# A change to a kernel

A Trainium2 kernel in raw Bass. Each change is traced through the code before it is run; then its result is given, and at the end why.

## The inputs

From the reference program:

~~~python
D_MODEL = 1024
BATCH = 1
SEQ = 512
DEPTH = 1
DEC_BATCH = 8
DEC_SEQ = 4
PAST_LEN = 4096
PAGE_SIZE = 128
S5_WIDTH = D_MODEL // 2
S5_GROUP = 16
S5_GROUPS = S5_WIDTH // S5_GROUP
S5_STATE = 64
CONV_WIDTH = D_MODEL // 2
CONV_K = 31
N_MEM = 256
XA_HEADS = 4
XA_HEAD_DIM = D_MODEL // 8
XA_WIDTH = XA_HEADS * XA_HEAD_DIM
N_BRANCH = 3
IN_WIDTH = S5_WIDTH + 2 * CONV_WIDTH + XA_WIDTH + N_BRANCH * D_MODEL
PEER_HEADS = 8
PEER_NKEYS = 128
PEER_N_EXPERTS = PEER_NKEYS * PEER_NKEYS
PEER_KEY_DIM = D_MODEL // 4
PEER_HALF = PEER_KEY_DIM // 2
PEER_TOPK = 16
PEER_BLOCK = 256
RMS_EPS = 1e-6
LN_EPS = 1e-5
kernel_name = 'hybrid_s5_conformer_memxattn_peer_step'
~~~

The reference program's inputs, by name, type and shape:

~~~text
x_prompt: float32 [1, 512, 1024]
x_sample: float32 [8, 4, 1024]
mem_prompt: float32 [1, 256, 1024]
state_ssm_re: float32 [1, 8, 32, 64]
state_ssm_im: float32 [1, 8, 32, 64]
state_conv: float32 [1, 8, 30, 512]
cache_mem_k: float32 [1, 8, 256, 4, 128]
cache_mem_v: float32 [1, 8, 256, 4, 128]
norm1_g: float32 [1, 1024]
w_in: float32 [1, 1024, 5120]
b_in: float32 [1, 5120]
s5_log_dt: float32 [1, 32]
s5_a_re: float32 [1, 32, 64]
s5_a_im: float32 [1, 32, 64]
s5_b_re: float32 [1, 32, 64, 16]
s5_b_im: float32 [1, 32, 64, 16]
s5_c_re: float32 [1, 32, 16, 64]
s5_c_im: float32 [1, 32, 16, 64]
s5_d: float32 [1, 32, 16]
s5_glu_w: float32 [1, 512, 512]
s5_glu_b: float32 [1, 512]
w_s5_proj: float32 [1, 512, 1024]
conv_dw_w: float32 [1, 31, 512]
conv_dw_b: float32 [1, 512]
conv_ln_g: float32 [1, 512]
conv_ln_b: float32 [1, 512]
w_conv_proj: float32 [1, 512, 1024]
mem_norm_g: float32 [1, 1024]
w_mem_k: float32 [1, 1024, 512]
w_mem_v: float32 [1, 1024, 512]
w_xa_proj: float32 [1, 512, 1024]
w_out: float32 [1, 1024, 1024]
norm2_g: float32 [1, 1024]
peer_w_q: float32 [1, 1024, 2048]
peer_sub_keys: float32 [1, 2, 128, 128]
peer_u: float32 [1, 16384, 1024]
peer_v: float32 [1, 16384, 1024]
final_norm_g: float32 [1024]
~~~

## The kernel

This version passes the check below. Parts that the changes do not touch are left out, as marked.

~~~python
from contextlib import ExitStack
import concourse.bass as bass
from concourse import mybir
F32 = mybir.dt.float32
I32 = mybir.dt.int32
U32 = mybir.dt.uint32
ALU = mybir.AluOpType
ACT = mybir.ActivationFunctionType
AX = mybir.AxisListType
P = 128
D = 1024
KD = D // P
HALF = 512 // P
SEQ, NB, NT = 512, 8, 4
TOK = SEQ + NB * NT
HT = TOK // 2
G, N, CG = 32, 64, 16
L = 8
NC = SEQ // L
TAPS = 31
PAD = TAPS - 1
ARUN = PAD + SEQ
SRUN = PAD + NT
AIN = ARUN + NB * SRUN
HEADS = 4
MEM = 256
PH = 8
TOPK = 16
TILES = SEQ // P
RMS_EPS, LN_EPS = 1e-6, 1e-5
PI = 3.141592653589793
TWO_PI_HI = 6.28125
TWO_PI_LO = 2 * PI - TWO_PI_HI
NEG = -3.0e38
RING = 8
# ... lines 36 to 40 left out
N_CONST = _at
N_S5 = 3 * G + 4 * G * CG
JOBS = (["ssm", "ssx"] + [f"k{c}" for c in range(4)] + ["v"]
# ... lines 44 to 52 left out
LOOP_JOBS = 12
JOB_NUMBER = {n: i for i, n in enumerate(JOBS)}
GATE0 = len(JOBS)
_after = _after_jobs = GATE0 + 4 * LOOP_JOBS
TAIL = [f"o{c}" for c in range(8)] + ["ss2"] + [f"{a}{t}" for t in range(5) for a in ("xt", "ht")]
for _i, _n in enumerate(TAIL):
    JOB_NUMBER[_n] = _after + _i
JOB = {n: (i % 4, i // 4) for n, i in JOB_NUMBER.items()}
ROUTE0 = _after + len(TAIL)
LOADS = ([f"k{c}" for c in range(4)] + [f"v{c}" for c in range(4)]
         + [f"{a}{c}" for c in range(4) for a in ("ag", "ai")]
         + [f"u{c}" for c in range(4)] + [f"q{c}" for c in range(4)] + [f"glu{c}" for c in range(4)])
WS = 6
LOAD = {n: (i % WS, i // WS) for i, n in enumerate(LOADS)}
# ... lines 67 to 71 left out
LOADED_BEFORE = {n: JOB_NUMBER["v" if LOADS[i - WS][0] == "v" else LOADS[i - WS]]
# ... lines 73 to 75 left out
def hybrid_step(nc, a, o):
    ctx = ExitStack()
    with ctx:
        def sem(name):
            return ctx.enter_context(nc.semaphore(name))
        arena = ctx.enter_context(nc.sbuf_tensor("arena", [P, 52992], F32))
        pairs = [ctx.enter_context(nc.psum_tensor(f"pair{i}", [P, 2, 512], F32)) for i in range(4)]
        ubuf = nc.dram_tensor("ubuf", [G * CG, TOK], F32, kind="Internal").ap()
        ybuf = nc.dram_tensor("ybuf", [G * CG, TOK], F32, kind="Internal").ap()
        def at(start, *shape):
            n = 1
            for x in shape:
                n *= x
            v = arena[:, start:start + n]
            names = "abcd"[:len(shape)]
            if len(shape) > 1:
                v = v.rearrange(f"p ({' '.join(names)}) -> p {' '.join(names)}",
                                **{x: s for x, s in zip(names[1:], shape[1:])})
            return v
        wring = at(0, WS, 1024)
        nT = at(6144, KD, TOK)
        R = 10496
        Tm = at(R, G, P)
        zz = at(R, HALF, TOK)
        ET = at(R + 4096, G, 192)
        xsq = at(R + 4096, KD, TOK)
        merged = at(R + 4096, KD, TOK)
        CL = at(R + 10240, G, L, CG)
        zg = at(R + 10240, HALF, TOK)
        Epad = at(R + 14336, G, 15, CG)
        Z = at(R + 14336, 2, G, NC + 1)
        Y = at(R + 14336 + 4160, G, NC)
        Ys = at(R + 14336 + 4160 + 2048, G, NB)
        h2T = at(R + 14336, KD, TOK)
        U = at(R + 22016, G, NC)
# ... lines 111 to 121 left out
        PT = at(R + 35256, HEADS, 2, P)
# ... lines 123 to 133 left out
        ST = at(R + 39864, 2, P)
# ... lines 135 to 140 left out
        SM = C0 + N_CONST + 2 * P
# ... lines 142 to 148 left out
        xbT = at(6144, KD, 5 * P)
        h2 = at(11264, 5, D)
        uring = at(16384, RING, D)
        vring = at(24576, RING, D)
# ... lines 153 to 155 left out
        sw = at(33792, 2, P)
        sc = at(34080, 5 * PH, 2, P)
        xb = at(44320, 5, D)
        expert = at(49440, 5 * PH, TOPK).bitcast(U32)
        gate = at(50080, 5 * PH, TOPK)
        Q0 = 50720
        dots = at(Q0, 2, TOPK)
# ... lines 163 to 170 left out
        iota16 = at(Q0 + 228, TOPK)
        qbuf = at(4096, 2, 5 * P)
        cand = at(5376, 16, 16)
        eq = at(5632, 16, 16)
        tv = at(5888, 2, TOPK)
        tif = at(5920, 2, TOPK)
        tiu = at(5952, 2, TOPK).bitcast(U32)
        cv = at(5984, TOPK)
        ciu = at(6000, TOPK).bitcast(U32)
        hlu = at(6016, 2, TOPK).bitcast(U32)
        hlf = at(6048, 2, TOPK)
        i12 = at(6080, 2, TOPK)
        ce = at(6112, TOPK)
        xbcur = at(6144, D)
        acc = at(7168, D)
        ytile = at(8192, D)
        gf = at(9216, D)
        def c(name, i=0, n=1):
            s = COLS[name][0] + i
            return const[:, s:s + n]
        consts_in, s5_in, x_in, mem_in, h0_in = (sem(n) for n in ("consts_in", "s5_in", "x_in", "mem_in", "h0_in"))
        w_in = [sem(f"w_in{i}") for i in range(WS)]
        full = [sem(f"full{i}") for i in range(4)]
        free = [sem(f"free{i}") for i in range(4)]
        made = sem("made")
        pool_step, dve_step, conv_step, scan_step, route_step = (sem(n) for n in (
            "pool_step", "dve_step", "conv_step", "scan_step", "route_step"))
        msq_ok, xsq_ok, rms_ok, m_ok, n_ok = (sem(n) for n in ("msq_ok", "xsq_ok", "rms_ok", "m_ok", "n_ok"))
        epad_ok, s5_scan_in = sem("epad_ok"), sem("s5_functions_ok")
        ain_zero, ain_ok, conv_out, mem_out, state_out = (sem(n) for n in (
            "ain_history_in", "ain_ok", "conv_out", "mem_out", "state_out"))
        us_zero, ubuf_ok, u_ok, scan_ok, ybuf_ok, y_in = (sem(n) for n in (
            "us_zero", "ubuf_ok", "u_in_chunks", "scan_ok", "ybuf_ok", "y_in"))
        max_ok, p_ok = sem("max_ok"), sem("p_ok")
        cin = [sem(f"cache_in{i}") for i in range(3)]
        c_used = [sem(f"cache_used{i}") for i in range(3)]
        zz_ok, zg_ok, lnx_ok, lsq_ok, lr_ok, cact_ok = (sem(n) for n in (
            "zz_ok", "zg_ok", "lnx_ok", "lsq_ok", "lr_ok", "cact_ok"))
        merged_ok, x2_in, h2sq_ok, h2r_ok, xbT_ok, gf_in, iota_ok = (sem(n) for n in (
            "merged_ok", "x2_in", "h2sq_ok", "h2r_ok", "xbT_ok", "gf_in", "iota_ok"))
        routed, cdiff, cexp, xload = (sem(n) for n in ("routed", "cdiff", "cexp", "xload"))
        u_in = [sem(f"u_in{i}") for i in range(RING)]
        v_in = [sem(f"v_in{i}") for i in range(RING)]
        u_used, v_used, gel_ok, w_ok, idxv_ok, diag_ok = (sem(n) for n in (
            "u_used", "v_used", "gel_ok", "w_ok", "idxv_ok", "diag_ok"))
        slot_free = sem("slot_free")
        vsum_used, acc_ok, fsq_ok, fms_ok, frt_ok, yt_ok, yt_out = (sem(n) for n in (
            "vsum_used", "acc_ok", "fsq_ok", "fms_ok", "frt_ok", "yt_ok", "yt_out"))
        block = ctx.enter_context(nc.Block())
        def pair(name):
            return pairs[JOB[name][0]]
        def filled(eng, name):
            p, n = JOB[name]
            eng.wait_ge(full[p], n + 1)
            return pairs[p]
        def emptied(eng, name):
            p, n = JOB[name]
            eng.wait_ge(free[p], n + 1)
        def drained(name):
            return free[JOB[name][0]]
        def flat(p, n=TOK):
            return p.rearrange("p a b -> p (a b)")[:, 0:n]
        def two(p):
            return p[:, :, 0:HT]
        def halves(v):
            return v.rearrange("p (a b) -> p a b", a=2)
        def utq(j):
            v = ut[:, j, :]
            return (v[:, 0:SEQ].rearrange("p (j c) -> p j c", j=L),
                    v[:, SEQ:].rearrange("p (t b) -> p t b", t=NT))
        def finish_act(act, t, rows):
            act.wait_ge(acc_ok, t + 1)
            if t:
                act.wait_ge(yt_out, 16 * t)
            act.activation(ytile[0:rows, :], acc[0:rows, :], ACT.Square, accum_out=fss[0:rows, :]).then_inc(fsq_ok, 1)
            act.wait_ge(fms_ok, t + 1)
            act.activation(frs[0:rows, :], frs[0:rows, :], ACT.Sqrt).then_inc(frt_ok, 1)
        @block.sync
        def _(sp):
            sp.dma_start(s5p, a["s5_pack"]).then_inc(s5_in, 16)
            sp.dma_start(memT, a["mem_t"]).then_inc(mem_in, 16)
            sp.dma_start(const, a["consts"]).then_inc(consts_in, 16)
            sp.dma_start(nT, a["x_t"]).then_inc(x_in, 16)
            def load(name, src, k=KD):
                s, n = LOAD[name]
                if n:
                    before = LOADED_BEFORE[name]
                    sp.wait_ge(full[before % 4], before // 4 + 1)
                sp.dma_start(wring[:, s, 0:k * P], src).then_inc(w_in[s], 16)
            for j in range(4):
                load(f"k{j}", a["w_mem_k"][j])
            for j in range(4):
                load(f"v{j}", a["w_mem_v"][j])
            sp.dma_start(h0.rearrange("p a b c -> p (a b c)"), a["h0"]).then_inc(h0_in, 16)
# ... lines 265 to 311 left out
            for t in range(TILES + 1):
                sp.wait_ge(yt_ok, t + 1)
                rows = P if t < TILES else NB * NT
                sp.dma_start(o["y"][t * P:t * P + rows, :], ytile[0:rows, :]).then_inc(yt_out, 16)
            sp.wait_ge(yt_out, 16 * (TILES + 1))
            sp.wait_ge(conv_out, 16 * (1 + HALF))
            sp.wait_ge(mem_out, 32)
            sp.wait_ge(state_out, 32)
        def loads_before_route(s):
            return (WROUTE0 - s + WS - 1) // WS
        @block.gpsimd
        def _(pool):
# ... lines 324 to 378 left out
            pool.iota(iota16.bitcast(I32), pattern=[[1, TOPK]], base=0, channel_multiplier=0).then_inc(iota_ok, 1)
            def gather_u(n, par):
                pool.wait_ge(routed, n + 1)
                for j in range(TOPK):
                    first = isinstance(n, int) and n == 0 and j < RING
                    if not first:
                        pool.wait_ge(u_used, TOPK * n + (j - RING + 1))
                        pool.sem_inc(slot_free, 1)
                    pool.indirect_dma_start(uring[:, j % RING, :], None, a["peer_u"],
                                            bass.IndirectOffsetOnAxis(ap=idx_u[:, par, j:j + 1], axis=0)
                                            ).then_inc(u_in[j % RING], 16)
            def gather_v(n, par):
                pool.wait_ge(idxv_ok, n + 1)
                for j in range(TOPK):
                    first = isinstance(n, int) and n == 0 and j < RING
                    if not first:
                        pool.wait_ge(v_used, TOPK * n + (j - RING + 1))
                        pool.sem_inc(slot_free, 1)
                    pool.indirect_dma_start(vring[:, j % RING, :], None, a["peer_v"],
                                            bass.IndirectOffsetOnAxis(ap=idx_v[:, par, j:j + 1], axis=0)
                                            ).then_inc(v_in[j % RING], 16)
            gather_u(0, 0)
# ... lines 401 to 408 left out
            with pool.Fori(5, 16) as i:
                gather_u(2 * i, 0)
                gather_v(2 * i - PH, 0)
                gather_u(2 * i + 1, 1)
                gather_v(2 * i + 1 - PH, 1)
            with pool.Fori(12, 16) as i:
                gather_v(2 * i, 0)
                gather_v(2 * i + 1, 1)
            n = TOPK * TILES * PH
            pool.wait_ge(routed, TILES * PH + 3)
            for j in range(32):
                pool.wait_ge(u_used, n + j - RING + 1)
# ... lines 421 to 429 left out
        def _(pe):
            def begin(name):
                p, n = JOB[name]
                if n:
                    pe.wait_ge(free[p], n)
                return pairs[p]
            def loaded(name):
                s, n = LOAD[name]
                pe.wait_ge(w_in[s], 16 * (n + 1))
                return wring[:, s, :].rearrange("p (k m) -> p k m", m=P)
            def product(ps, w, rhs, k, step=True):
                for j in range(k):
                    for h in range(2):
                        mm = pe.matmul(ps[:, h, 0:HT], w[:, j, :], rhs[:, j, h * HT:(h + 1) * HT],
                                       start=(j == 0), stop=(j == k - 1))
                return mm
            def weighted(name, rhs, k=KD):
                w = loaded(name)
                ps = begin(name)
                product(ps, w, rhs, k).then_inc(full[JOB[name][0]], 1)
# ... lines 450 to 485 left out
            for b in range(4):
                ps = flat(begin(f"T{b}"), 1024).rearrange("p (g i o) -> p g i o", g=8, i=L)
                for g in range(8):
                    for i in range(L):
                        mm = pe.matmul(ps[:, g, i, :], Epad[:, 8 * b + g, L - 1 - i:2 * L - 1 - i, :],
                                       s5C[:, 8 * b + g, :], start=True, stop=True)
                mm.then_inc(full[JOB[f"T{b}"][0]], 1)
                ps = flat(begin(f"ET{b}"), 1024).rearrange("p (g n) -> p g n", g=8)
                for g in range(8):
                    mm = pe.transpose(ps[:, g, :], Epad[:, 8 * b + g, 0:L, :].rearrange("p s i -> p (s i)"), ident)
# ... lines 496 to 499 left out
            for e in range(2):
                for h in range(2):
                    ps = flat(begin(f"z{e}{h}"), 1024).rearrange("p (g n) -> p g n", g=16)
                    for g in range(16):
                        mm = pe.matmul(ps[:, g, :], ET[:, 16 * h + g, 64 * e:64 * e + P], U[:, 16 * h + g, :],
# ... lines 505 to 508 left out
            def scores(t):
                if t == 0:
                    for n in ("q0", "q1", "q2", "q3", "k0", "k1", "k2", "k3", "v"):
                        emptied(pe, n)
                ps = flat(begin(f"as{t}"), 1024).rearrange("p (h m) -> p h m", h=HEADS)
                for h in range(HEADS):
                    mm = pe.matmul(ps[:, h, :], qT[:, h, t * P:(t + 1) * P], kT[:, h, :], start=True, stop=True)
                mm.then_inc(full[JOB[f"as{t}"][0]], 1)
            def turn(t):
                pe.wait_ge(p_ok, t + 1)
                ps = flat(begin(f"at{t}"), 1024).rearrange("p (h c m) -> p h c m", h=HEADS, c=2)
                for h in range(HEADS):
                    for m in range(2):
                        mm = pe.transpose(ps[:, h, m, :], Pm[:, h, m * P:(m + 1) * P], ident)
                mm.then_inc(full[JOB[f"at{t}"][0]], 1)
            def values(t):
                emptied(pe, f"at{t}")
                ps = begin(f"ao{t}")
                for h in range(HEADS):
                    for m in range(2):
                        mm = pe.matmul(ps[:, 0, h * P:(h + 1) * P], vm[:, m, h * P:(h + 1) * P], PT[:, h, m, :],
                                       start=(m == 0), stop=(m == 1))
                mm.then_inc(full[JOB[f"ao{t}"][0]], 1)
# ... lines 532 to 578 left out
            for h in range(2):
                ps = flat(begin(f"y{h}"), 1024).rearrange("p (g n) -> p g n", g=16)
                for g in range(16):
                    gg = 16 * h + g
                    pe.matmul(ps[:, g, :], Tm[:, gg, :], U[:, gg, :], start=True, stop=False)
                    mm = pe.matmul(ps[:, g, :], CL[:, gg, :, :].rearrange("p i o -> p (i o)"), Z[:, 0, gg, 0:NC],
                                   start=False, stop=True)
                mm.then_inc(full[JOB[f"y{h}"][0]], 1)
            ps = begin("ys")
            pe.wait_ge(h0_in, 16)
            for g in range(G):
                pe.matmul(ps[:, 0, NB * g:NB * (g + 1)], Tm[:, g, :], Us[:, g, :], start=True, stop=False)
                mm = pe.matmul(ps[:, 0, NB * g:NB * (g + 1)], CL[:, g, :, :].rearrange("p i o -> p (i o)"),
                               h0[:, 0, g, :], start=False, stop=True)
            mm.then_inc(full[JOB["ys"][0]], 1)
            ps = begin("zs")
# ... lines 595 to 615 left out
            with pe.Fori(0, 4) as i:
                for r in range(2):
                    for b in range(6):
# ... lines 619 to 622 left out
                        w = wring[:, s, :].rearrange("p (k m) -> p k m", m=P)
                        mm = product(pairs[p], w, nT if b < 3 else (zg, cact, qT)[b - 3], KD if b < 3 else HALF)
                        mm.then_inc(full[p], 1)
            pe.wait_ge(merged_ok, 2 * KD)
            for j in range(8):
                weighted(f"o{j}", merged)
            ps = begin("ss2")
            for k in range(KD):
                pe.wait_ge(h2sq_ok, k + 1)
                for h in range(2):
                    mm = pe.matmul(ps[:, h, 0:HT], ones, h2sq[:, k, h * HT:(h + 1) * HT],
                                   start=(k == 0), stop=(k == KD - 1))
            mm.then_inc(full[JOB["ss2"][0]], 1)
            pe.wait_ge(xbT_ok, KD)
            for t in range(TILES + 1):
                ps = flat(begin(f"xt{t}"), 1024)
                for k in range(KD):
                    mm = pe.transpose(ps[:, k * P:(k + 1) * P], xbT[:, k, t * P:(t + 1) * P], ident)
                mm.then_inc(full[JOB[f"xt{t}"][0]], 1)
                ps = flat(begin(f"ht{t}"), 1024)
                rows = P if t < TILES else NB * NT
                for k in range(KD):
                    mm = pe.transpose(ps[0:rows, k * P:(k + 1) * P], h2T[:, k, t * P:t * P + rows], ident)
                mm.then_inc(full[JOB[f"ht{t}"][0]], 1)
            keys = c("keys", 0, 256).rearrange("p (s k) -> p s k", s=2)
            with pe.Fori(0, 4) as i:
                for r in range(2):
                    for b in range(4):
                        job = ROUTE0 + 4 * r + b
                        p = job % 4
                        pe.wait_ge(free[p], job // 4 + 2 * i)
                        if b < 2:
                            s = 2 * r + b
                            pe.wait_ge(w_in[s], 16 * (loads_before_route(s) + 1) + 16 * i)
                            w = wring[:, s, :].rearrange("p (k m) -> p k m", m=P)
                            mm = product(pairs[p], w, xbT, KD)
                            mm.then_inc(full[p], 1)
                        else:
                            qj = job - 2
                            pe.wait_ge(free[qj % 4], qj // 4 + 1 + 2 * i)
                            for t in range(TILES + 1):
                                mm = pe.matmul(flat(pairs[p], 640)[:, t * P:(t + 1) * P],
                                               qbuf[:, b - 2, t * P:(t + 1) * P], keys[:, b - 2, :],
                                               start=True, stop=True)
                            mm.then_inc(full[p], 1)
            def sum_v(n, par):
                if not (isinstance(n, int) and n < 2):
                    pe.wait_ge(vsum_used, n - 1)
                for j in range(TOPK):
                    pe.wait_ge(v_in[j % RING], 32 * n + 16 * (j // RING + 1))
                    pe.wait_ge(diag_ok, TOPK * n + j + 1)
                    for h in range(2):
                        mm = pe.matmul(pairs[par][:, h, :], diag[:, j % RING, :],
                                       vring[:, j % RING, h * 512:(h + 1) * 512],
                                       start=(j == 0), stop=(j == TOPK - 1))
                    mm.then_inc(v_used, 1)
            for p in range(4):
                pe.wait_ge(free[p], (ROUTE0 + 32 - p + 3) // 4)
            sum_v(0, 0)
            sum_v(1, 1)
            with pe.Fori(1, 16) as i:
                sum_v(2 * i, 0)
                sum_v(2 * i + 1, 1)
            n = TOPK * TILES * PH
            pe.wait_ge(vsum_used, TILES * PH - 1)
            for j in range(32):
                pe.wait_ge(v_in[j % RING], 16 * (2 * TILES * PH + j // RING + 1))
                pe.wait_ge(diag_ok, n + j + 1)
                for h in range(2):
                    mm = pe.matmul(pairs[0][0:32, h, :], diag[:, j % RING, 0:32],
                                   vring[:, j % RING, h * 512:(h + 1) * 512], start=(j == 0), stop=(j == 31))
                mm.then_inc(v_used, 1)
        @block.scalar
        def _(act):
            act.wait_ge(mem_in, 16)
            for k in range(KD):
                act.activation(msq[:, k, :], memT[:, k, :], ACT.Square).then_inc(msq_ok, 1)
            act.wait_ge(x_in, 16)
            for k in range(KD):
                act.activation(xsq[:, k, :], nT[:, k, :], ACT.Square).then_inc(xsq_ok, 1)
            act.wait_ge(s5_in, 16)
            act.activation(at(tab, G), s5p[:, 0:G], ACT.Tanh, scale=1.0 / 16).then_inc(s5_scan_in, 1)
            act.wait_ge(epad_ok, 1)
            act.activation(at(tab + 288 * 2, 288), at(tab + 288 * 2, 288), ACT.Tanh, scale=0.5).then_inc(s5_scan_in, 1)
            act.activation(at(tab + 288 * 3, 288), at(tab, 288), ACT.Sin)
            act.activation(at(tab + 288 * 4, 288), at(tab + 288, 288), ACT.Sin)
            act.activation(at(tab + 2304, G), at(tab + 2304, G), ACT.Sin, scale=0.5).then_inc(s5_scan_in, 1)
            act.wait_ge(consts_in, 16)
            emptied(act, "ssm")
            act.activation(mr, mr, ACT.Sqrt).then_inc(rms_ok, 1)
            emptied(act, "ssx")
            act.activation(xr, xr, ACT.Sqrt).then_inc(rms_ok, 1)
            for j in range(4):
                ps = filled(act, f"k{j}")
                act.activation(kT[:, j, :], ps[:, 0, 0:MEM], ACT.Copy).then_inc(drained(f"k{j}"), 1)
            ps = filled(act, "v")
            act.activation(vm.rearrange("p a b -> p (a b)"), flat(ps, 1024), ACT.Copy).then_inc(drained("v"), 1)
            hist = ain[:, :, ARUN:].rearrange("p c (b k) -> p c b k", b=NB)
            for j in range(4):
                ps = filled(act, f"ag{j}")
                if j >= 2:
                    act.wait_ge(ain_ok, j - 1)
                act.activation(halves(sg[:, j % 2, :]), two(ps), ACT.Sigmoid, bias=c("b_in", 8 + j)
                               ).then_inc(drained(f"ag{j}"), 1)
                ps = filled(act, f"ai{j}")
                act.activation(ain[:, j, PAD:PAD + HT], ps[:, 0, 0:HT], ACT.Identity, bias=c("b_in", 4 + j))
                act.activation(ain[:, j, PAD + HT:ARUN], ps[:, 1, 0:SEQ - HT], ACT.Identity, bias=c("b_in", 4 + j))
                act.activation(hist[:, j, :, PAD:], ps[:, 1, SEQ - HT:HT].rearrange("p (b t) -> p b t", b=NB),
                               ACT.Identity, bias=c("b_in", 4 + j)).then_inc(drained(f"ai{j}"), 1)
            for j in range(4):
                ps = filled(act, f"u{j}")
# ... lines 734 to 740 left out
            for b in range(4):
                ps = flat(filled(act, f"T{b}"), 1024)
                act.activation(Tm[:, 8 * b:8 * b + 8, :].rearrange("p g n -> p (g n)"), ps, ACT.Copy
                               ).then_inc(drained(f"T{b}"), 1)
                ps = flat(filled(act, f"ET{b}"), 1024).rearrange("p (g n) -> p g n", g=8)
                act.activation(ET[:, 8 * b:8 * b + 8, 0:P], ps, ACT.Copy)
                act.activation(ET[:, 8 * b:8 * b + 8, P:], ps[:, :, 0:64], ACT.Copy).then_inc(drained(f"ET{b}"), 1)
            for e in range(2):
                for h in range(2):
                    ps = flat(filled(act, f"z{e}{h}"), 1024).rearrange("p (g n) -> p g n", g=16)
                    act.activation(Z[:, e, 16 * h:16 * h + 16, 1:], ps, ACT.Copy).then_inc(drained(f"z{e}{h}"), 1)
            for j in range(4):
# ... lines 753 to 756 left out
            for t in range(TILES):
                ps = flat(filled(act, f"as{t}"), 1024).rearrange("p (h m) -> p h m", h=HEADS)
                act.wait_ge(max_ok, t + 1)
                for h in range(HEADS):
                    ins = act.activation(Pm[:, h, :], ps[:, h, :], ACT.Exp, bias=nmx[:, h:h + 1], scale=scale,
                                         accum_out=asum[:, h:h + 1])
                ins.then_inc(drained(f"as{t}"), 1)
                ps = filled(act, f"at{t}")
                act.activation(PT.rearrange("p h c m -> p (h c m)"), flat(ps, 1024), ACT.Copy
                               ).then_inc(drained(f"at{t}"), 1)
                ps = filled(act, f"ao{t}")
# ... lines 768 to 804 left out
            with act.Fori(0, 4) as i:
                for r in range(2):
                    for b in range(3):
                        job = GATE0 + 6 * r + b
                        act.wait_ge(full[job % 4], job // 4 + 1 + 3 * i)
                        act.wait_ge(merged_ok, 2 * r + 4 * i)
                        act.activation(halves(gsg[:, r, b, :]), two(pairs[job % 4]), ACT.Sigmoid,
                                       bias=const[:, bass.ds(16 + 8 * b + r + 2 * i, 1)]
                                       ).then_inc(free[job % 4], 1)
# ... lines 814 to 818 left out
            for t in range(TILES + 1):
                ps = filled(act, f"xt{t}")
                act.activation(xb[:, t, :], flat(ps, 1024), ACT.Copy).then_inc(drained(f"xt{t}"), 1)
                ps = filled(act, f"ht{t}")
                rows = P if t < TILES else NB * NT
                act.activation(h2[0:rows, t, :], flat(ps, 1024)[0:rows, :], ACT.Copy).then_inc(drained(f"ht{t}"), 1)
            with act.Fori(0, 4) as i:
                for r in range(2):
                    for b in range(4):
                        job = ROUTE0 + 4 * r + b
                        p = job % 4
                        ps = pairs[p]
                        act.wait_ge(full[p], job // 4 + 1 + 2 * i)
                        if b < 2:
# ... lines 833 to 836 left out
                        else:
                            v = sc.rearrange("p (t h) s k -> p t h s k", t=5)
                            act.activation(v[:, :, bass.ds(2 * i + r, 1), b - 2, :].rearrange("p t h k -> p t (h k)"),
                                           flat(ps, 640).rearrange("p (t k) -> p t k", t=5),
                                           ACT.Copy).then_inc(free[p], 1)
            def exp_of(n):
                act.wait_ge(cdiff, n + 1)
                act.activation(ce, cv, ACT.Exp, accum_out=esum).then_inc(cexp, 1)
            def gelu_of(n, par):
                act.wait_ge(u_used, TOPK * n + TOPK)
                act.activation(gel[:, par, :], dots[:, par, :], ACT.Gelu).then_inc(gel_ok, 1)
            def diags(n, lo, hi):
                for j in range(lo, hi):
                    if not (isinstance(n, int) and n == 0 and j < RING):
                        act.wait_ge(v_used, TOPK * n + (j - RING + 1))
                    act.activation(diag[:, j % RING, :], ident, ACT.Copy,
                                   scale=gate.rearrange("p a b -> p (a b)")[:, bass.ds(TOPK * n + j, 1)]
                                   ).then_inc(diag_ok, 1)
# ... lines 855 to 860 left out
            for t in range(1, TILES):
                def step(n, r):
                    act.wait_ge(w_ok, n - PH + 1)
                    diags(n - PH, 0, RING)
                    gelu_of(n, r)
                    exp_of(n + 2)
                    diags(n - PH, RING, TOPK)
                if t == 1:
                    step(PH, 0)
                    step(PH + 1, 1)
                with act.Fori(4 * t + (t == 1), 4 * t + 4) as i:
                    step(2 * i, 0)
                    step(2 * i + 1, 1)
                finish_act(act, t - 1, P)
            with act.Fori(12, 15) as i:
                for r in range(2):
# ... lines 877 to 879 left out
                    diags(2 * i + r, RING, TOPK)
            act.wait_ge(w_ok, TILES * PH)
            diags(30, 0, TOPK)
            diags(31, 0, TOPK)
            finish_act(act, TILES - 1, P)
            n = TOPK * TILES * PH
            act.wait_ge(u_used, n + 32)
            act.activation(gel.rearrange("p a b -> p (a b)"), dots.rearrange("p a b -> p (a b)"), ACT.Gelu
                           ).then_inc(gel_ok, 1)
            act.wait_ge(w_ok, TILES * PH + 1)
            for j in range(32):
                act.wait_ge(v_used, n + j - RING + 1)
# ... lines 892 to 894 left out
        def _(dve):
            steps = [0]
            def link(ins):
                steps[0] += 1
                ins.then_inc(dve_step, 1)
                dve.wait_ge(dve_step, steps[0])
            tt, ts, stt = dve.tensor_tensor, dve.tensor_scalar, dve.scalar_tensor_tensor
            W = 9 * G
            def tb(i):
                return at(tab + 288 * i, 9, G)
# ... lines 905 to 931 left out
            link(stt(th, q1, -TWO_PI_LO, th, ALU.mult, ALU.add))
            link(ts(th, th, -PI, PI, ALU.max, ALU.min))
            link(ts(q1, th, -1.0, None, ALU.mult))
            link(tt(q1, q1, th, ALU.max))
# ... lines 936 to 995 left out
            def bs(v):
                return v.rearrange("p g i -> p (g i)").rearrange("p (g i) -> p g i", i=CG)
# ... lines 998 to 1048 left out
            with dve.Fori(0, NC // 4) as i:
                for r in range(4):
# ... lines 1051 to 1054 left out
                    for e in range(2):
                        ins = tt(dve_t[:, 1, e * G:(e + 1) * G],
                                 flatZ[:, (1 - e) * G:(2 - e) * G, bass.ds(4 * i + r, 1)]
                                 .rearrange("p a b -> p (a b)"), B8[:, e, :], ALU.mult)
                    ins.then_inc(scan_step, 1)
                    dve.wait_ge(scan_step, n + 1 + per * i)
                    tt(dve_t[:, 0, :], dve_t[:, 0, :], dve_t[:, 1, :], ALU.add).then_inc(scan_step, 1)
# ... lines 1062 to 1066 left out
            for t in range(TILES):
                ps = flat(filled(dve, f"as{t}"), 1024).rearrange("p (h m) -> p h m", h=HEADS)
                link(dve.tensor_reduce(mx, ps, AX.X, ALU.max))
                ts(nmx, mx, -scale, None, ALU.mult).then_inc(max_ok, 1)
# ... lines 1071 to 1079 left out
            for h in range(2):
                ps = flat(filled(dve, f"y{h}"), 1024).rearrange("p (g n) -> p g n", g=16)
                for g in range(16):
                    ins = stt(Y[:, 16 * h + g, :], U[:, 16 * h + g, :], c("d", 16 * h + g), ps[:, g, :],
                              ALU.mult, ALU.add)
                ins.then_inc(drained(f"y{h}"), 1)
            ps = filled(dve, "ys")
            for g in range(G):
                ins = stt(Ys[:, g, :], Us[:, g, :], c("d", g), ps[:, 0, NB * g:NB * (g + 1)], ALU.mult, ALU.add)
            ins.then_inc(drained("ys"), 1)
            dve.wait_ge(h0_in, 16)
            ps = filled(dve, "zs")
# ... lines 1092 to 1098 left out
            for j in range(HALF):
                ins = stt(halves(cact[:, j, :]), two(ps), -1.0 / 512, halves(cact[:, j, :]), ALU.mult, ALU.add)
                if j < HALF - 1:
                    ins.then_inc(lnx_ok, 1)
            ins.then_inc(drained("lnm"), 1)
            ps = filled(dve, "lnv")
            ts(halves(lrs), two(ps), 1.0 / 512, LN_EPS, ALU.mult, ALU.add).then_inc(drained("lnv"), 1)
# ... lines 1106 to 1114 left out
            with dve.Fori(0, 4) as i:
                for r in range(2):
                    dst = mflat[:, bass.ds((2 * i + r) * TOK, TOK)]
                    for b in range(3):
                        gj, job = GATE0 + 6 * r + b, GATE0 + 6 * r + 3 + b
                        dve.wait_ge(free[gj % 4], gj // 4 + 1 + 3 * i)
                        dve.wait_ge(full[job % 4], job // 4 + 1 + 3 * i)
                        tt(halves(gtmp if b else dst), halves(gsg[:, r, b, :]), two(pairs[job % 4]), ALU.mult
                           ).then_inc(free[job % 4], 1)
                        dve.wait_ge(free[job % 4], job // 4 + 1 + 3 * i)
# ... lines 1125 to 1146 left out
            expf, gatf = expert.rearrange("p n k -> p (n k)"), gate.rearrange("p n k -> p (n k)")
            def route(n, par, head=None, stage=True):
                local = [0]
                def step(ins):
                    local[0] += 1
                    ins.then_inc(route_step, 1)
                    dve.wait_ge(route_step, local[0])
                if head is not None:
                    for b in (2, 3):
                        job = ROUTE0 + 4 * head + b
                        dve.wait_ge(free[job % 4], job // 4 + 1)
                dve.sem_clear(route_step)
                step(dve.tensor_copy(sw.rearrange("p s k -> p (s k)"), scf[:, bass.ds(n * 2 * P, 2 * P)]))
                for s in range(2):
                    v = sw[:, s, :]
                    step(dve.max(tv[:, s, 0:8], v))
                    step(dve.max_index(tiu[:, s, 0:8], tv[:, s, 0:8], v))
                    step(dve.match_replace(v, tv[:, s, 0:8], v, NEG))
                    step(dve.max(tv[:, s, 8:16], v))
                    step(dve.max_index(tiu[:, s, 8:16], tv[:, s, 8:16], v))
                step(tt(cand, tv[:, 0, :].unsqueeze(2).to_broadcast([P, 16, 16]),
                        tv[:, 1, :].unsqueeze(1).to_broadcast([P, 16, 16]), ALU.add))
                cf = cand.rearrange("p a b -> p (a b)")
                step(dve.max(cv[:, 0:8], cf))
                step(dve.max_index(ciu[:, 0:8], cv[:, 0:8], cf))
                step(dve.match_replace(cf, cv[:, 0:8], cf, NEG))
                step(dve.max(cv[:, 8:16], cf))
                step(dve.max_index(ciu[:, 8:16], cv[:, 8:16], cf))
                step(ts(hlu[:, 0, :], ciu, 4, None, ALU.logical_shift_right))
                step(ts(hlu[:, 1, :], ciu, 15, None, ALU.bitwise_and))
                step(dve.tensor_copy(hlf, hlu))
                step(dve.tensor_copy(tif, tiu))
                step(dve.tensor_copy(i12[:, 0, 0:1], cv[:, 0:1]))
                ts(cv, cv, i12[:, 0, 0:1], None, ALU.subtract).then_inc(cdiff, 1)
                dve.wait_ge(cdiff, n + 1)
                for s in range(2):
                    step(tt(eq, hlf[:, s, :].unsqueeze(2).to_broadcast([P, 16, 16]),
                            iota16.unsqueeze(1).to_broadcast([P, 16, 16]), ALU.is_equal))
                    step(tt(eq, eq, tif[:, s, :].unsqueeze(1).to_broadcast([P, 16, 16]), ALU.mult))
                    step(dve.tensor_reduce(i12[:, s, :], eq, AX.X, ALU.add))
                step(stt(i12[:, 0, :], i12[:, 0, :], 128.0, i12[:, 1, :], ALU.mult, ALU.add))
                step(dve.tensor_copy(expf[:, bass.ds(n * TOPK, TOPK)], i12[:, 0, :]))
                dve.wait_ge(cexp, n + 1)
                step(dve.reciprocal(ers, esum))
                step(ts(gatf[:, bass.ds(n * TOPK, TOPK)], ce, ers, None, ALU.mult))
                if stage:
                    dve.tensor_copy(idx_u[:, par, :], i12[:, 0, :]).then_inc(routed, 1)
                    dve.wait_ge(routed, n + 1)
            def dot(n, par, x):
                for j in range(TOPK):
                    dve.wait_ge(u_in[j % RING], 32 * n + 16 * (j // RING + 1))
                    u = uring[:, j % RING, :]
                    dve.tensor_tensor_reduce(u, u, x, 1.0, 0.0, ALU.mult, ALU.add, dots[:, par, j:j + 1]
                                             ).then_inc(u_used, 1)
            def weigh(n, par):
                dve.wait_ge(gel_ok, n + 1)
                w = gatf[:, bass.ds(n * TOPK, TOPK)]
                tt(w, w, gel[:, par, :], ALU.mult).then_inc(w_ok, 1)
            def stage_v(n, par):
                dve.tensor_copy(idx_v[:, par, :], expf[:, bass.ds(n * TOPK, TOPK)]).then_inc(idxv_ok, 1)
            def add_v(n, par):
                dve.wait_ge(vsum_used, n)
                dve.wait_ge(v_used, TOPK * n + TOPK)
                tt(acc, acc, flat(pairs[par], 1024), ALU.add).then_inc(vsum_used, 1)
            def finish(t, rows):
                dve.wait_ge(vsum_used, min(PH * (t + 1), PH * TILES + 1))
                dve.sem_inc(acc_ok, 1)
                dve.wait_ge(fsq_ok, t + 1)
                ts(frs[0:rows, :], fss[0:rows, :], 1.0 / D, RMS_EPS, ALU.mult, ALU.add).then_inc(fms_ok, 1)
                dve.wait_ge(frt_ok, t + 1)
                link(dve.reciprocal(frs[0:rows, :], frs[0:rows, :]))
                stt(ytile[0:rows, :], acc[0:rows, :], frs[0:rows, 0:1], gf[0:rows, :], ALU.mult, ALU.mult
                    ).then_inc(yt_ok, 1)
            for t in range(TILES + 1):
                emptied(dve, f"ht{t}")
            route(0, 0, 0)
            route(1, 1, 1)
            for i in range(3):
                for r in range(2):
                    dot(2 * i + r, r, xb[:, 0, :])
                    route(2 * i + r + 2, r, 2 * i + r + 2)
                    weigh(2 * i + r, r)
            for r in range(2):
                dot(6 + r, r, xb[:, 0, :])
                route(8 + r, r)
                weigh(6 + r, r)
            dve.wait_ge(gf_in, 16)
            dve.wait_ge(w_ok, PH)
            stage_v(0, 0)
            stage_v(1, 1)
            for t in range(1, TILES):
                if t > 1:
                    dve.wait_ge(yt_ok, t - 1)
                dve.tensor_copy(acc, h2[:, t - 1, :])
                dve.tensor_copy(xbcur, xb[:, t, :]).then_inc(xload, 1)
                dve.wait_ge(xload, t)
                with dve.Fori(4 * t, 4 * t + 4) as i:
                    for r in range(2):
                        n = 2 * i + r
                        dot(n, r, xbcur)
                        route(n + 2, r)
                        weigh(n, r)
                        add_v(n - PH, r)
                        stage_v(n - PH + 2, r)
                finish(t - 1, P)
            dve.wait_ge(yt_ok, TILES - 1)
            dve.tensor_copy(acc, h2[:, TILES - 1, :]).then_inc(xload, 1)
            dve.wait_ge(xload, TILES)
            with dve.Fori(12, 15) as i:
                for r in range(2):
                    n = 2 * i + r
                    route(n + 10, r, stage=False)
                    add_v(n, r)
                    stage_v(n + 2, r)
            ef = expf[:, TILES * PH * TOPK:].rearrange("p (j q) -> p j q", q=4)
            gq = gatf[:, TILES * PH * TOPK:].rearrange("p (j q) -> p j q", q=4)
            for q in range(4):
                rows = slice(32 * q, 32 * q + 32)
                dve.tensor_copy(idx_s[rows, :], ef[rows, :, q])
                ins = dve.tensor_copy(gate_s[rows, :], gq[rows, :, q])
            ins.then_inc(routed, 1)
            dve.wait_ge(routed, TILES * PH + 3)
            add_v(30, 0)
            add_v(31, 1)
            finish(TILES - 1, P)
            for j in range(32):
                dve.wait_ge(u_in[j % RING], 16 * (2 * TILES * PH + j // RING + 1))
                u = uring[:, j % RING, :]
                dve.tensor_tensor_reduce(u, u, xb[:, TILES, :], 1.0, 0.0, ALU.mult, ALU.add,
                                         dots.rearrange("p a b -> p (a b)")[:, j:j + 1]).then_inc(u_used, 1)
            dve.wait_ge(gel_ok, TILES * PH + 1)
            tt(gate_s, gate_s, gel.rearrange("p a b -> p (a b)"), ALU.mult).then_inc(w_ok, 1)
            dve.wait_ge(v_used, TOPK * TILES * PH + 32)
            dve.wait_ge(yt_ok, TILES)
            tt(acc[0:32, :], h2[0:32, TILES, :], flat(pairs[0], 1024)[0:32, :], ALU.add).then_inc(vsum_used, 1)
            finish(TILES, NB * NT)
OUTS = (("y", (TOK, D)), ("ssm_p", (P, G)), ("ssm_s", (P, G, NB)), ("conv_p", (P, HALF, PAD)),
        ("conv_s", (P, HALF, NB, PAD)), ("mem_k", (P, HEADS, MEM)), ("mem_v", (P, 2, 512)))
def kernel(x_prompt, x_sample, mem_prompt, state_ssm_re, state_ssm_im, state_conv,
           cache_mem_k, cache_mem_v, norm1_g, w_in, b_in, s5_log_dt, s5_a_re, s5_a_im,
           s5_b_re, s5_b_im, s5_c_re, s5_c_im, s5_d, s5_glu_w, s5_glu_b, w_s5_proj,
           conv_dw_w, conv_dw_b, conv_ln_g, conv_ln_b, w_conv_proj, mem_norm_g,
           w_mem_k, w_mem_v, w_xa_proj, w_out, norm2_g, peer_w_q, peer_sub_keys,
           peer_u, peer_v, final_norm_g):
    import numpy as np
    import concourse.bacc as bacc
    from concourse.bass_utils import run_bass_kernel_spmd
    def cols(v):
        return np.asarray(v).reshape(-1, P).T
    def blocks(w):
        w = np.asarray(w)
        k, m = w.shape
        return np.ascontiguousarray(w.reshape(k // P, P, m // P, P).transpose(2, 1, 0, 3)).reshape(m // P, P, k)
    def stack(re, im):
        re, im = np.asarray(re), np.asarray(im)
        return np.concatenate([np.moveaxis(re, 1, 0), np.moveaxis(im, 1, 0)], 0)
    x = np.concatenate([np.asarray(x_prompt)[0], np.asarray(x_sample).reshape(NB * NT, D)], 0)
    conv_w = np.asarray(conv_dw_w)[0].T.reshape(HALF, P, TAPS).transpose(1, 0, 2).reshape(P, HALF * TAPS)
    keys = np.asarray(peer_sub_keys)[0].transpose(2, 0, 1).reshape(P, 2 * P)
    d_rows = np.tile(np.asarray(s5_d)[0].T, (L, 1))
    consts = np.concatenate([cols(b_in[0]), cols(norm1_g[0]), cols(mem_norm_g[0]), cols(norm2_g[0]),
                             cols(s5_glu_b[0]), conv_w, cols(conv_dw_b[0]), cols(conv_ln_g[0]),
                             cols(conv_ln_b[0]), d_rows, keys], 1)
    br, bi, cr, ci = (np.asarray(v)[0] for v in (s5_b_re, s5_b_im, s5_c_re, s5_c_im))
    cr, ci = cr.transpose(0, 2, 1), ci.transpose(0, 2, 1)
    ar, ai = np.asarray(s5_a_re)[0], np.asarray(s5_a_im)[0]
    s5 = np.concatenate([np.tile(np.asarray(s5_log_dt), (P, 1)), stack(ar, ar), stack(ai, ai)]
                        + [stack(*v).reshape(P, G * CG) for v in ((br, bi), (bi, br), (cr, ci), (ci, cr))], 1)
    hr, hi = (np.asarray(v)[0].transpose(1, 2, 0) for v in (state_ssm_re, state_ssm_im))
    given = {
        "x_t": x.T.reshape(KD, P, TOK).transpose(1, 0, 2),
        "mem_t": np.asarray(mem_prompt)[0].T.reshape(KD, P, MEM).transpose(1, 0, 2),
        "consts": consts, "s5_pack": s5,
        "h0": np.stack([stack(hr, hi), stack(hi, hr)], 1).reshape(P, 2 * G * NB),
        "conv_hist": np.asarray(state_conv)[0].transpose(2, 0, 1).reshape(HALF, P, NB, PAD).transpose(1, 0, 2, 3),
        "cache_k": np.asarray(cache_mem_k)[0].transpose(0, 3, 2, 1).reshape(NB, P, HEADS * MEM),
        "cache_v": np.asarray(cache_mem_v)[0].reshape(NB, 2, P, 512).transpose(0, 2, 1, 3).reshape(NB, P, 1024),
        "w_in": blocks(w_in[0]), "w_mem_k": blocks(w_mem_k[0]), "w_mem_v": blocks(w_mem_v[0]),
        "glu_w": blocks(s5_glu_w[0]),
        "proj": np.stack([blocks(w[0]) for w in (w_s5_proj, w_conv_proj, w_xa_proj)]),
        "w_out": blocks(w_out[0]), "peer_q": blocks(peer_w_q[0]),
        "peer_u": np.asarray(peer_u)[0], "peer_v": np.asarray(peer_v)[0],
        "final_g": np.asarray(final_norm_g),
    }
    nc = bacc.Bacc("TRN2", target_bir_lowering=False, num_devices=1)
    given = {f"in_{k}": np.ascontiguousarray(v) for k, v in given.items()}
    a = {k[3:]: nc.dram_tensor(k, v.shape, mybir.dt.from_np(v.dtype), kind="ExternalInput").ap()
         for k, v in given.items()}
    o = {k: nc.dram_tensor(f"out_{k}", shape, F32, kind="ExternalOutput").ap() for k, shape in OUTS}
# ... lines 1336 to 1338 left out
    def rows(v):
        return v[0:N], v[N:P]
# ... lines 1341 to 1348 left out
~~~

## The check

Each version is built for the chip and then run in the instruction-level simulator with its race detector on. The run must end, and the outputs must be finite and agree with the reference within bounds. A version can fail by a data race, a semaphore race, a deadlock, NaN or inf, wrong values, a read of memory that it has not written, or a refusal by the build. The simulator fills memory that was never written with NaN and refuses most reads of bytes that still belong to an earlier tile. The race detector takes semaphore waits and drains, with what follows from them, as order. Queue order serves between TensorE's matmuls and transposes, except in the row-tile case below; on another engine it does not order a compute instruction's write after an earlier compute instruction's read, whatever the distance. It also counts as data races, when nothing orders them, two engines on one PSUM bank and 32-partition quadrant, reads included; two matmuls from different row tiles of one tiling mode into one bank and quadrant; and two Pool instructions in which different Q7 cores both read or both write the same 16 partitions, the cores being counted from each operand's start partition. A wait on an engine's compute instruction covers its earlier compute instructions. Most reads of SBUF or PSUM bytes last written under another tensor's name are refused, padding included.

## Change 1, to the kernel above

~~~diff
--- before.py
+++ after.py
@@ -1205,7 +1205,6 @@
             def stage_v(n, par):
                 dve.tensor_copy(idx_v[:, par, :], expf[:, bass.ds(n * TOPK, TOPK)]).then_inc(idxv_ok, 1)
             def add_v(n, par):
-                dve.wait_ge(vsum_used, n)
                 dve.wait_ge(v_used, TOPK * n + TOPK)
                 tt(acc, acc, flat(pairs[par], 1024), ALU.add).then_inc(vsum_used, 1)
             def finish(t, rows):
@@ -1248,6 +1247,7 @@
                         weigh(n, r)
                         add_v(n - PH, r)
                         stage_v(n - PH + 2, r)
+                        dve.wait_ge(vsum_used, n - PH + 1)
                 finish(t - 1, P)
             dve.wait_ge(yt_ok, TILES - 1)
             dve.tensor_copy(acc, h2[:, TILES - 1, :]).then_inc(xload, 1)
@@ -1255,9 +1255,10 @@
             with dve.Fori(12, 15) as i:
                 for r in range(2):
                     n = 2 * i + r
-                    route(n + 10, r, stage=False)
                     add_v(n, r)
                     stage_v(n + 2, r)
+                    route(n + 10, r, stage=False)
+                    dve.wait_ge(vsum_used, n + 1)
             ef = expf[:, TILES * PH * TOPK:].rearrange("p (j q) -> p j q", q=4)
             gq = gatf[:, TILES * PH * TOPK:].rearrange("p (j q) -> p j q", q=4)
             for q in range(4):
@@ -1267,6 +1268,7 @@
             ins.then_inc(routed, 1)
             dve.wait_ge(routed, TILES * PH + 3)
             add_v(30, 0)
+            dve.wait_ge(vsum_used, 31)
             add_v(31, 1)
             finish(TILES - 1, P)
             for j in range(32):
~~~

### Trace

1. Hunks in order.
   - Hunk 1: `add_v` loses `dve.wait_ge(vsum_used, n)` ahead of its read-modify-write of `acc`. It touches `acc`, `pairs[par]` and `vsum_used`.
   - Hunk 2: the t loop gains `dve.wait_ge(vsum_used, n - PH + 1)` after `stage_v`.
   - Hunk 3: in `Fori(12, 15)`, `route(n + 10, r, stage=False)` moves behind `add_v` and `stage_v`, and `dve.wait_ge(vsum_used, n + 1)` follows it. It touches `cdiff`, `cexp`, `v_used`, `idxv_ok` and the routing scratch.
   - Hunk 4: `dve.wait_ge(vsum_used, 31)` goes between `add_v(30, 0)` and `add_v(31, 1)`.

2. Hunks 1 and 2: is each `acc` update still ordered after the previous one?
   - t=1, n=8: `add_v(0, 0)` increments `vsum_used` to 1, and the new wait asks for 1. At n=9, `add_v(1, 1)` therefore starts after the first add.
   - Middle trip, n=20: `add_v(12)` raises it to 13 and the wait is 13.
   - Last trip, n=31: `add_v(23)` makes 24 and the wait is 24; then `finish(2, P)` asks for min(24, 33) = 24.
   - The copy into `acc` at the head of each t is followed by a copy that increments `xload`, with `dve.wait_ge(xload, t)`, which covers the earlier instruction. The chain is whole, and a wait on the engine's own completed add cannot block.

3. Does the lost wait expose `idx_v` or the PSUM pair? `stage_v(n - PH + 2)` overwrites the slot used by `gather_v(n - PH)`. The kept `dve.wait_ge(v_used, TOPK * n + TOPK)` requires all 16 matmuls of that item, each behind `v_in`, so the gathers have landed. For the PSUM pair, PE still waits `vsum_used >= n - 1` before reusing `pairs[par]`. Both are closed by kept lines.

4. Hunk 4: `add_v(30, 0)` makes 31, then the wait for 31, then `add_v(31, 1)`. For `add_v(30)` itself, the preceding guard is the final trip of the hunk 3 loop, n=29: wait for 30. `finish(3)` asks for min(32, 33) = 32. Ordered throughout.

5. Hunk 3, first trip i=12, r=0, n=24. The new DVE order is `add_v(24, 0)`, `stage_v(26, 0)`, `route(34, 0, stage=False)`. The first wait is `v_used >= 16*24 + 16 = 400`. Who raises `v_used` from 384 to 400? PE does, in `sum_v(24, 0)`, where each j waits `diag_ok >= 384 + j + 1`. The last eight need `diag_ok` 393 to 400, and so ACT's `diags(24, RING, TOPK)`.

6. What must ACT pass before that call? In its `Fori(12, 15)` loop the printed last line of each step is `diags(2 * i + r, RING, TOPK)`; the three lines before it (877 to 879) are left out. The printed lines still fix where the exponentials sit, by count. `route` waits `cexp >= n + 1`, so routes 34 to 39 need exponentials 34 to 39. The t steps call `exp_of(n + 2)` up to n=31, that is, up to 33. After the loop ACT prints only `diags(30)`, `diags(31)`, `finish_act` and the tail, with no exponential. The six missing ones must come from the loop's six steps, in the lines ahead of the second `diags` half. The split at `RING` fits an `exp_of(2 * i + r + 10)` between the halves.

7. Can `exp_of(34)` finish? It runs `act.wait_ge(cdiff, 35)`. `cdiff` is raised once per `route`; routes 0 to 33 give 34. The 35th comes from `route(34)`, which now stands behind `add_v(24)` in the DVE stream. The old order issued `route(34)` first, so `cdiff` reached 35 and ACT went on to the second half.

8. The cycle in numbers:
   - DVE waits `v_used >= 400`.
   - PE can do j=0..7 at most (`diag_ok` 392, `v_used` 392) and waits `diag_ok >= 393`.
   - ACT waits `cdiff >= 35` before any diagonal from 393 on.
   - DVE would raise `cdiff` only after its own wait.

   Could ACT's first half be the blocker instead? It needs `v_used` up to 16*24 + 7 - 8 + 1 = 384, which item 23 supplies. No other printed instruction increments `cdiff`, so nothing breaks the cycle.

9. Remaining places. `route(34)` writes scratch disjoint from `acc` and `idx_v`. `stage_v(26)` reads `expf` of item 26, finished long before. `route_step` is cleared after its last increment was waited for. Nothing here adds an earlier race, and no operand or shape changes.

10. Weighing: hunks 1, 2 and 4 keep the order. Hunk 3 closes a DVE–ACT–PE cycle on its first trip, on every schedule. The one dependence on unseen lines is the position of exponential 34, which the count of exponentials settles. The forecast is a hang in the last prompt-tile loop.

Verdict before the run: it deadlocks (chance of passing: 3 in 100).

### Result

The version deadlocked.

~~~text
DeadlockException: Deadlock detected!
simulate(): machine quiescent with 16 timeline(s) still parked — deadlock:
  Core 0: DVE waits for PE, PE waits for ACT, ACT waits for DVE.
  The program has branches, so an instruction said to be still to come may never run.
  Core 0: DVE is stuck at I-10090 (TensorTensor, kernel.py:1209): v_used (Sem185) is 392 and must be >= 400. PE I-4119 (Matmult, kernel.py:675) adds 1 on each pass of its loop, and PE is stuck in that loop at I-4168; 63 more instructions would add to it.
  Core 0: PE is stuck at I-4168 (Matmult, kernel.py:675): diag_ok (Sem189) is 392 and must be >= 393. ACT I-6046 (Activation, kernel.py:852) adds 1 on each pass of its loop, and ACT is stuck in that loop at I-6118; 95 more instructions would add to it.
  Core 0: ACT is stuck at I-6118 (Activation, kernel.py:844): cdiff (Sem165) is 34 and must be >= 35. DVE I-10159 (TensorScalarPtr, kernel.py:1180) would add 1, but comes 27 instructions after I-10090, where DVE is stuck; 1 
~~~

## Trying a fix

Step 8 found this cycle: DVE at `v_used` 392 of 400, PE at `diag_ok` 392 of 393, ACT at `cdiff` 34 of 35. The reordering in hunk 3 set it off; `route(n + 10, r, stage=False)` must again precede `add_v(n, r)`, keeping the new wait.

~~~diff
--- before.py
+++ after.py
@@ -1256,7 +1256,7 @@
                 for r in range(2):
                     n = 2 * i + r
+                    route(n + 10, r, stage=False)
                     add_v(n, r)
                     stage_v(n + 2, r)
-                    route(n + 10, r, stage=False)
                     dve.wait_ge(vsum_used, n + 1)
             ef = expf[:, TILES * PH * TOPK:].rearrange("p (j q) -> p j q", q=4)
~~~

Route 34 raises `cdiff` to 35 before DVE waits for `v_used` 400, so ACT can build the last diagonals and PE can finish item 24; the other five steps follow suit. The wait for `vsum_used` at n + 1 still orders each `acc` update before the next, and `add_v(30, 0)` finds 30 already waited for. No operand, slot or count changes. The remaining risk is an ordering that the deadlock hid, which looks small. Chance of passing: 95 in 100.

The patched version passed the check.

The pass confirms the cycle was the only fault that the check found; the patched version was not run on a chip. The patch cures it and keeps the later `vsum_used` waits, but gives up hunk 3's placing of `route` behind `add_v`. Keeping that placing would likely need ACT's exponential behind both `diags` halves, in lines left out. No run tested hunks 1, 2 or 4 alone.

## Why change 1 failed

An increment placed behind a wait that depends on it never comes. This follows from the code's own waits; the Trainium skill, in "PSUM — Partial Sum Buffer", gives ScalarE and VectorE strict FIFO queues and keeps matmuls in program order. Before the change, each trip's `route` signalled ACT ahead of the `v_used` wait in `add_v`. A chip would hang too (not run).

The trace in hindsight. Steps 5 to 8 decided it, and they hold.

Step 6 inferred, from a count over left-out lines, that exponential 34 stands between the two `diags` halves. The message settles that doubt: ACT is stuck in `exp_of` with the second half still to come. Step 9 called the scratch disjoint from `idx_v`, whose address is not printed. Step 3 counted 16 matmuls for an item: `sum_v` issues 32, two for each j, and the second of each two adds 1 to `v_used`; the step's conclusion stands. Steps 2 and 4 held the `acc` order whole. The deadlock came before the adds of items 30 and 31; the patched version ran them, with the wait for 31 between, and passed.

To carry over. When a call that signals another engine is moved behind a wait, follow that wait back through every engine, in a loop on each kind of trip, and check that nothing it still needs waits for the moved call's increment.
